# A change to a kernel

A Trainium2 kernel in Tile for eight cores. Each change is traced through the code before it is run; then its result is given, and at the end why.

## The inputs

From the reference program:

~~~python
D_MODEL = 1024
BATCH = 1
SEQ = 512
DEPTH = 1
D_MIX = D_MODEL
D_CONV = 512
N_CONV_GROUPS = 8
CONV_WIDTH = 3
N_HEADS = 8
HEAD_DIM = 64
D_ATTN = N_HEADS * HEAD_DIM
D_IN = 3 * D_CONV + 3 * D_ATTN
MOBA_BLOCK = 256
MOBA_TOPK = 3
Q_CHUNK = 64
N_GROUPS = 4
EXPERTS_PER_GROUP = 8
N_EXPERTS = N_GROUPS * EXPERTS_PER_GROUP
TOP_K_INNER = 2
D_EXPERT = 512
DISPATCH_BLOCK = 256
PLE_DIM = 256
LN_EPS = 1e-5
DEEPNORM_ALPHA = (2 * DEPTH) ** 0.25
DEEPNORM_BETA = (8 * DEPTH) ** -0.25
kernel_name = "hymba_conv_moba_hmoe_deepnorm"
_drawn_inputs = setup_float32
def setup_float32(seed: int = 0) -> dict:
    key = jax.random.key(0)
    ks = jax.random.split(key, 20)
    f32 = jnp.float32
    nrm = lambda k, shape, sc: jax.random.normal(k, shape, f32) * sc
    L = DEPTH
    return {
        "x": nrm(ks[0], (BATCH, SEQ, D_MODEL), 1.0),
        "p": nrm(ks[1], (DEPTH, BATCH, SEQ, PLE_DIM), 1.0),
        "w_in": nrm(ks[2], (L, D_MODEL, D_IN), D_MODEL ** -0.5),
        "w_conv": nrm(ks[3], (L, CONV_WIDTH, D_CONV), CONV_WIDTH ** -0.5),
        "w_out": nrm(ks[4], (L, D_MIX, D_MODEL), D_MIX ** -0.5 * DEEPNORM_BETA),
        "ln1_g": 1.0 + nrm(ks[5], (L, D_MODEL), 0.02),
        "ln1_b": nrm(ks[6], (L, D_MODEL), 0.02),
        "w_router_g": nrm(ks[7], (L, D_MODEL, N_GROUPS), D_MODEL ** -0.5),
        "b_router_g": nrm(ks[8], (L, N_GROUPS), 0.01),
        "w_router_e": nrm(ks[9], (L, D_MODEL, N_EXPERTS), D_MODEL ** -0.5),
        "b_router_e": nrm(ks[10], (L, N_EXPERTS), 0.01),
        "w_gate": nrm(ks[11], (L, N_EXPERTS, D_MODEL, D_EXPERT), D_MODEL ** -0.5),
        "w_up": nrm(ks[12], (L, N_EXPERTS, D_MODEL, D_EXPERT), D_MODEL ** -0.5),
        "w_down": nrm(ks[13], (L, N_EXPERTS, D_EXPERT, D_MODEL), D_EXPERT ** -0.5 * DEEPNORM_BETA),
        "w_ple_gate": nrm(ks[14], (L, D_MODEL, D_MODEL), D_MODEL ** -0.5),
        "w_ple_proj": nrm(ks[15], (L, PLE_DIM, D_MODEL), PLE_DIM ** -0.5 * DEEPNORM_BETA),
        "ln2_g": 1.0 + nrm(ks[16], (L, D_MODEL), 0.02),
        "ln2_b": nrm(ks[17], (L, D_MODEL), 0.02),
    }
def setup_float32(seed=0):
    import zlib
    import numpy as np
    out = dict(_drawn_inputs(seed))
    spreads = {}
    factors = {'b_router_g': 21.743, 'b_router_e': 8.0, 'ln2_g': 8.181, 'ln2_b': 8.22}
    for name, (base, spread) in spreads.items():
        noise = np.random.default_rng([zlib.crc32(name.encode()), seed]).standard_normal(out[name].shape)
        drawn = base * np.exp(spread * noise) if base else spread * noise
        out[name] = __import__('jax').numpy.asarray(drawn.astype(out[name].dtype))
    for name, factor in factors.items():
        out[name] = (out[name] * factor).astype(out[name].dtype)
    return out
def setup_inputs():
    return {k: jnp.asarray(v).astype(jnp.bfloat16) for k, v in setup_float32(0).items()}
~~~

## The kernel

This version passes the check below. Parts that the changes do not touch are left out, as marked.

~~~python
import math
import concourse.bass as bass
from concourse import mybir
from concourse.kernels.custom_comms.operand import DstId, get_peer_info, remote_transfer
from concourse.libnrt import ArmIdentity
BF = mybir.dt.bfloat16
F32 = mybir.dt.float32
I32 = mybir.dt.int32
U32 = mybir.dt.uint32
ALU = mybir.AluOpType
ACT = mybir.ActivationFunctionType
AX = mybir.AxisListType
G = [list(range(8))]
ALPHA = 2.0 ** 0.25
EPS = 1e-5
CAP = 64
DEPTH = 6
BATCH_A = 15
BATCH_B = 7
BATCH_C = 2
WARM_RS1 = 0
WARM_ROUTER = 3
WARM_WALL = 6
NEG = -1.0e30
CORES = ("core_a", "core_b", "hbm")
def input_shard_spec():
    return {
        "w_gate": (None, CORES, None, None),
        "w_up": (None, CORES, None, None),
        "w_down": (None, CORES, None, None),
        "w_ple_gate": (None, None, CORES),
        "w_ple_proj": (None, None, CORES),
    }
def kernel(tc, ins, outs):
# ... lines 35 to 40 left out
    def order(later, earlier, sync=False):
        later = getattr(later, "ins", later)
        earlier = getattr(earlier, "ins", earlier)
        cls = mybir.DependencyClass.Sync if sync else mybir.DependencyClass.NoSync
        tc.add_manual_dep(later, earlier.name, mybir.DependencyInfo(cls, mybir.DependencyReason.DATA), reason="order")
    with tc.sbuf_pool(name="big", bufs=1) as big, tc.sbuf_pool(name="wk", bufs=2) as wk:
        nc.scalar.preload_act_table_set("natural_log_exp_and_others")
        ones = big.tile([128, 128], BF, name="ones")
        nc.gpsimd.memset(ones[:], 1.0)
        ident = big.tile([128, 128], BF, name="ident")
        nc.gpsimd.affine_select(
            out=ident[:], in_=ones[:], pattern=[[-1, 128]], compare_op=ALU.is_equal, fill=0.0, base=0, channel_multiplier=1
        )
        zer = big.tile([128, 512], BF, name="zer")
        nc.vector.memset(zer[:], 0.0)
        cmask = big.tile([128, 128], BF, name="cmask")
        nc.gpsimd.affine_select(
            out=cmask[:], in_=zer[:, 0:128], pattern=[[-1, 128]], compare_op=ALU.is_ge, fill=NEG, base=0, channel_multiplier=1
        )
        triu = big.tile([128, 128], BF, name="triu")
        nc.gpsimd.affine_select(
            out=triu[:], in_=ones[:], pattern=[[1, 128]], compare_op=ALU.is_gt, fill=0.0, base=0, channel_multiplier=-1
        )
        iotas = big.tile([128, 64], BF, name="iotas")
        nc.gpsimd.iota(iotas[:], pattern=[[1, 64]], base=1, channel_multiplier=0, allow_small_or_imprecise_dtypes=True)
        hsel = big.tile([2, 128], BF, name="hsel")
        nc.gpsimd.affine_select(
            out=hsel[:].rearrange("h (g c) -> h g c", g=2),
            in_=ones[0:2, :].rearrange("h (g c) -> h g c", g=2),
            pattern=[[1, 2], [0, 64]],
            compare_op=ALU.is_equal,
            fill=0.0,
            base=0,
            channel_multiplier=-1,
        )
        iou = big.tile([64, 32], U32, name="iou")
        nc.gpsimd.iota(iou[:], pattern=[[1, 32]], base=0, channel_multiplier=0)
        pair = big.tile([128, 128], F32, name="pair")
        nc.vector.tensor_scalar(out=pair[:, 0:64], in0=ident[:, 0:64], scalar1=0.5, scalar2=None, op0=ALU.mult)
        nc.vector.scalar_tensor_tensor(
            out=pair[:, 0:64], in0=ident[:, 64:128], scalar=0.5, in1=pair[:, 0:64], op0=ALU.mult, op1=ALU.add
        )
        nc.vector.tensor_copy(out=pair[:, 64:128], in_=pair[:, 0:64])
        pairs = big.tile([128, 128], F32, name="pairs")
        nc.vector.tensor_copy(out=pairs[0:64, :], in_=pair[0:64, :])
        nc.vector.tensor_scalar(out=pairs[64:128, :], in0=pair[64:128, :], scalar1=-1.0, scalar2=None, op0=ALU.mult)
        sel = big.tile([128, 4, 64], BF, name="sel")
        nc.vector.memset(sel[:], 0.0)
        selr = big.tile([128, 16], F32, name="selr")
        nc.vector.tensor_reduce(
            out=selr[:], in_=ident[:].rearrange("p (r q) -> p q r", q=16), axis=AX.X, op=ALU.add
        )
        for t in range(4):
            nc.vector.tensor_copy(out=sel[:, t, t * 16 : t * 16 + 16], in_=selr[:])
        epst = big.tile([128, 1], F32, name="epst")
        nc.vector.memset(epst[:], EPS)
        lnat = big.tile([128, 1], F32, name="lnat")
        nc.vector.memset(lnat[:], math.log(ALPHA))
        def P(i):
            return tc.keep_in_program_order(i)
        def mm(*a, **k):
            return P(nc.tensor.matmul(*a, **k))
        def tr(*a, **k):
            return P(nc.tensor.transpose(*a, **k))
        part2 = big.tile([128, 4, 1024], BF, name="part2")
        xs = []
        for t in range(4):
            xt_ = big.tile([128, 1024], BF, name=f"x{t}", tag=f"x{t}")
            P(nc.sync.dma_start(out=xt_[:], in_=x[t * 128 : (t + 1) * 128, :]))
            xs.append(xt_)
        wi = big.tile([128, 8, 6, 64], BF, name="wi", tag="wi")
        w_in_v = w_in.rearrange("(k p) (s r c) -> p k s r c", p=128, s=6, r=8)
        for s in (3, 4, 5, 0, 2, 1):
            P(nc.sync.dma_start(out=wi[:, :, s, :], in_=w_in_v[:, :, s, bass.ds(pid, 1), :].squeeze(2)))
        wo = big.tile([128, 1024], BF, name="wo", tag="wo")
        w_out_v = w_out.rearrange("(g r c) d -> g r c d", g=2, r=8)
        for g in range(2):
            P(nc.sync.dma_start(out=wo[(1 - g) * 64 : (2 - g) * 64, :], in_=w_out_v[g, bass.ds(pid, 1), :, :].squeeze(0)))
        wcv = big.tile([128, 3], BF, name="wcv")
# ... lines 120 to 123 left out
        wcf = big.tile([128, 3], F32, name="wcf")
        nc.gpsimd.tensor_copy(out=wcf[0:64, :], in_=wcv[0:64, :])
        cdg = big.tile([128, 3, 64], BF, name="cdg")
        for j in range(3):
            nc.gpsimd.tensor_scalar(
                out=cdg[0:64, j, :],
                in0=ident[0:64, 0:64],
                scalar1=wcf[0:64, j : j + 1],
                scalar2=None,
                op0=ALU.mult,
            )
        gbr = big.tile([2, 4, 512], BF, name="gbr")
        for i, n in enumerate(("ln1_g", "ln1_b", "ln2_g", "ln2_b")):
            nc.gpsimd.dma_start(out=gbr[:, i, :], in_=ins[n][0].rearrange("(h d) -> h d", h=2))
        wre = big.tile([128, 2, 4, 32], BF, name="wre")
        wrg = big.tile([128, 2, 4, 4], BF, name="wrg")
# ... lines 140 to 142 left out
        wr = big.tile([128, 8, 40], BF, name="wr")
# ... lines 144 to 146 left out
        rb = big.tile([1, 40], BF, name="rb")
# ... lines 148 to 150 left out
        wga = big.tile([128, 4, 8, 512], BF, name="wga")
        wua = big.tile([128, 4, 8, 512], BF, name="wua")
        wda = big.tile([128, 4, 4, 1024], BF, name="wda")
        wg, wu, wd = ([w[:, e] for e in range(4)] for w in (wga, wua, wda))
        p_sb = big.tile([128, 4, 256], BF, name="p_sb")
        wpp = big.tile([128, 2, 128], BF, name="wpp")
        wpg = big.tile([128, 8, 128], BF, name="wpg")
        queue = []
        def pieces(tile_, src, n):
            k = tile_.shape[1]
            for i in range(n):
                sl = slice(i * k // n, (i + 1) * k // n)
                queue.append((tile_[:, sl, :], src[:, sl, :]))
        queue.append((wpp[:], ins["w_ple_proj"][0].rearrange("(p k) c -> p k c", k=2)))
# ... lines 165 to 171 left out
        for e in range(4):
            pieces(wg[e], ins["w_gate"][0, e].rearrange("(k p) f -> p k f", p=128), 4)
            pieces(wu[e], ins["w_up"][0, e].rearrange("(k p) f -> p k f", p=128), 4)
        for cs, n in ((slice(0, 512), 2), (slice(512, 768), 1), (slice(768, 1024), 1)):
            for e in range(4):
                src = ins["w_down"][0, e].rearrange("(k p) d -> p k d", p=128)
# ... lines 178 to 181 left out
        issued = []
        def weights(n, gate=None):
            for i in range(n):
                if not queue:
                    return
                dst, src = queue.pop(0)
                d = P(nc.sync.dma_start(out=dst, in_=src))
                if len(issued) >= DEPTH:
                    order(d, issued[-DEPTH], sync=True)
                if gate is not None and i == 0:
                    order(d, gate, sync=True)
                issued.append(d)
        weights(BATCH_A)
        pv_id = nc.vector.partition_id()
        pg_id = nc.gpsimd.partition_id()
        selx = big.tile([128, 4, 64], BF, name="selx")
# ... lines 198 to 200 left out
        xT = big.tile([128, 8, 512], BF, name="xT")
        qT = big.tile([64, 512], BF, name="qT")
        kT = big.tile([64, 512], BF, name="kT")
        v_sb = big.tile([128, 4, 64], BF, name="v_sb")
        mixT = big.tile([128, 512], BF, name="mixT")
        gb = {n: big.tile([128, 512], BF, name=n) for n in ("ln1_g", "ln1_b", "ln2_g", "ln2_b")}
        with tc.psum_pool(name="ps1", bufs=2) as ps:
            def warm1(n):
                wt = ps.tile([128, 512], F32, name="wt1", tag="po", bufs=1)
                for i in range(n):
                    mm(wt[:], lhsT=zer[:, 0:128], rhs=zer[:], start=(i == 0), stop=(i == n - 1))
            warm1(5)
            for t in range(4):
                pta = ps.tile([128, 5, 128], BF, name="xta", tag="tp")
                ptb = ps.tile([128, 3, 128], BF, name="xtb", tag="mm")
# ... lines 216 to 220 left out
            def project(outs_, k0, k1):
                for k in range(k0, k1):
                    for half, (ap, s) in enumerate(outs_):
                        mm(
                            ap[half * 64 : half * 64 + 64, :],
                            lhsT=wi[:, k, s, :],
                            rhs=xT[:, k, :],
                            start=(k == 0),
                            stop=(k == 7),
                        )
            pq = ps.tile([128, 512], F32, name="pq", tag="tp")
            pk = ps.tile([128, 512], F32, name="pk", tag="tp")
# ... lines 233 to 235 left out
            scA = ps.tile([128, 512], F32, name="scA", tag="scA", bufs=1)
            scB = ps.tile([128, 512], F32, name="scB", tag="scB", bufs=1)
            scC = ps.tile([128, 256], F32, name="scC", tag="scC", bufs=1)
            sc = [scB[:, 384:512], scC[:, :], scB[:, 0:384], scA[:, :]]
            pr, ri = [None] * 4, [None] * 4
            def scores(t):
                n = (t + 1) * 128
                mm(sc[t], lhsT=qT[:, t * 128 : n], rhs=kT[:, 0:n], start=True, stop=False)
                mm(sc[t][:, t * 128 : n], lhsT=ident[:], rhs=cmask[:], start=False, stop=True)
            nms = [wk.tile([128, 1], F32, name=f"nm{t}") for t in range(4)]
            def row_max(t):
                P(nc.vector.tensor_reduce(out=nms[t][:], in_=sc[t], axis=AX.X, op=ALU.max, negate=True))
            def softmax(t):
                pr[t] = big.tile([128, (t + 1) * 128], BF, name=f"pr{t}")
                rs = wk.tile([128, 1], F32, name=f"rs{t}")
                P(
                    nc.scalar.activation(
                        out=pr[t][:], in_=sc[t], func=ACT.Exp, bias=nms[t][:], scale=1.0, accum_out=rs[:]
                    )
                )
                r = wk.tile([128, 1], F32, name=f"ri{t}")
                P(nc.vector.reciprocal(out=r[:], in_=rs[:]))
                ri[t] = big.tile([128, 128], BF, name=f"dg{t}")
                P(nc.vector.tensor_scalar(out=ri[t][:], in0=ident[:], scalar1=r[:], scalar2=None, op0=ALU.mult))
            pTs_ = [None] * 4
            def probs_t(t, tag):
                ptp = ps.tile([128, 4, 128], F32, name="ptp", tag=tag, bufs=1 if tag == "scB" else 2)
                for kb in range(t + 1):
                    mm(ptp[:, kb, :], lhsT=pr[t][:, kb * 128 : (kb + 1) * 128], rhs=ri[t][:], start=True, stop=True)
                pT = big.tile([128, 4, 128], BF, name=f"pT{t}")
                if t < 1:
                    P(nc.vector.tensor_copy(out=pT[:, 0 : t + 1, :], in_=ptp[:, 0 : t + 1, :]))
                else:
                    P(nc.scalar.copy(out=pT[:, 0 : t + 1, :], in_=ptp[:, 0 : t + 1, :]))
                pTs_[t] = pT
            def values(t):
                n = (t + 1) * 128
                for kb in range(t + 1):
                    mm(
                        po[0:64, t * 128 : n],
                        lhsT=v_sb[:, kb, :],
                        rhs=pTs_[t][:, kb, :],
                        start=(kb == 0),
                        stop=(kb == t),
                    )
            pvT = ps.tile([128, 512], F32, name="pvT", tag="mm")
            pcb = ps.tile([128, 512], F32, name="pcb", tag="mm")
# ... lines 283 to 290 left out
            vT = big.tile([64, 512], BF, name="vT")
            P(nc.scalar.copy(out=vT[:], in_=pvT[0:64, :]))
            cbs = big.tile([128, 512], F32, name="cbs", tag="fc")
            P(nc.scalar.copy(out=cbs[64:128, :], in_=pcb[64:128, :]))
            pch = ps.tile([128, 512], F32, name="pch", tag="po", bufs=1)
            pcc = ps.tile([128, 512], F32, name="pcc", tag="tp")
# ... lines 297 to 299 left out
            ccs = big.tile([64, 512], F32, name="ccs", tag="fb")
            u = big.tile([64, 514], BF, name="u")
            nc.vector.memset(u[:, 0:2], 0.0)
            for g in range(2):
                cs = slice(g * 256, (g + 1) * 256)
                P(nc.scalar.copy(out=ccs[:, cs], in_=pcc[64:128, cs]))
                P(
                    nc.vector.tensor_tensor(
                        out=u[:, g * 256 + 2 : g * 256 + 258], in0=pch[0:64, cs], in1=ccs[:, cs], op=ALU.mult
                    )
                )
            pvt = ps.tile([128, 4, 64], BF, name="pvt", tag="scA", bufs=1)
# ... lines 312 to 317 left out
            yc = [ps.tile([128, 256], F32, name=f"yc{g}", tag=("scC", "tp")[g], bufs=(1, 2)[g]) for g in range(2)]
            for g in range(2):
                cs = slice(g * 256, (g + 1) * 256)
                for j in range(3):
                    mm(
# ... lines 323 to 328 left out
                P(
                    nc.vector.tensor_tensor(
                        out=mixT[64:128, cs], in0=yc[g][64:128, :], in1=cbs[64:128, cs], op=ALU.mult
                    )
                )
            po = ps.tile([128, 512], F32, name="po", tag="po", bufs=1)
            for t in (3, 2, 0, 1):
                values(t)
            for g in range(2):
                cs = slice(g * 256, (g + 1) * 256)
                P(nc.scalar.copy(out=mixT[0:64, cs], in_=po[0:64, cs]))
        ps_cm = tc.psum_pool(name="ps2", bufs=2, reuse_waits="tile")
        ps = ps_cm.__enter__()
        def warm(n, cols=512):
            if n == 0:
                return
            wt = ps.tile([128, 512], F32, name="wt", tag="b")
            for i in range(n):
                mm(wt[:, 0:cols], lhsT=zer[:, 0:128], rhs=zer[:, 0:cols], start=(i == 0), stop=(i == n - 1))
        part1 = big.tile([128, 4, 1024], BF, name="part1")
        rs1 = big.tile([128, 4, 1024], BF, name="rs1")
        for h in range(2):
            for t in range(4):
                if t < 2:
                    pm = ps.tile([128, 512], F32, name="pm", tag="b")
                else:
                    pm = ps.tile([128, 512], F32, name="pm", tag="c", bufs=3)
                mm(pm[:], lhsT=mixT[:, t * 128 : (t + 1) * 128], rhs=wo[:, h * 512 : (h + 1) * 512], start=True, stop=True)
                dst = part1[:, t, h * 512 : (h + 1) * 512]
                if t % 2 == 0:
                    last_pm = nc.vector.tensor_scalar(out=dst, in0=pm[:], scalar1=1.0 / ALPHA, scalar2=None, op0=ALU.mult)
                else:
                    last_pm = nc.scalar.mul(out=dst, in_=pm[:], mul=1.0 / ALPHA)
        PIECES1 = ((0, 0, 512), (1, 0, 256), (1, 256, 256))
        PIECES2 = ((0, 0, 512), (1, 0, 256), (1, 256, 128), (1, 384, 128))
        mark = big.tile([1, 8], F32, name="mark")
        marks = iter(range(8))
        def marker():
            i = next(marks)
            return P(nc.gpsimd.memset(mark[:, i : i + 1], 0.0))
        def send_partial(c, src, dst, i, piece):
            h, c0, n = piece
            return c.remote_dma_broadcast_einops(
                dst[:, :, h * 512 + c0 : h * 512 + c0 + n],
                src[:, :, h * 512 + c0 : h * 512 + c0 + n],
                remote_sem=c.sems[i],
                rearrange="R (S p) t c -> S (R p) t c",
                sizes={"t": 4, "p": 16},
            )
        def wait_partials(c, dst, i, piece, tot):
            h, c0, n = piece
            c.wait_inc(c.sems[i], tot, acquire=[dst[:, :, h * 512 + c0 : h * 512 + c0 + n]])
        def sum_partials(dst, piece, acc, start=False):
            h, c0, n = piece
            rows = slice(h * 64, (h + 1) * 64)
            for cs, z in acc:
                c1, c2 = max(c0, cs.start), min(c0 + n, cs.stop)
                for t in range(4 if c1 < c2 else 0):
                    mm(
                        z[rows, c1 - cs.start : c2 - cs.start],
                        lhsT=sel[:, t, :],
                        rhs=dst[:, t, h * 512 + c1 : h * 512 + c2],
                        start=(start and t == 0),
                        stop=(t == 3 and c2 == cs.stop),
                    )
        def layer_norm(z, g, b, dst, wa, wb):
            st = wk.tile([128, 4, 6], F32, name="st")
            for cs, t in z:
                for k in range(cs.start // 128, cs.stop // 128):
                    c1 = k * 128 - cs.start
                    P(nc.vector.bn_stats(out=st[:, k, :], in_=t[:, c1 : c1 + 128]))
            mv = wk.tile([128, 2], F32, name="mv")
            nc.vector.bn_aggr(out=mv[:], in_=st[:])
            pp = ps.tile([128, 3], F32, name="pp", tag="sm", bufs=1)
            warm(wa)
            mm(pp[:, 0:2], lhsT=pair[:], rhs=mv[:], start=True, stop=True)
            mm(pp[:, 2:3], lhsT=pairs[:], rhs=mv[:, 0:1], start=True, stop=True)
            warm(wb)
            ms = wk.tile([128, 3], F32, name="ms")
            nc.vector.tensor_copy(out=ms[:], in_=pp[:])
            var = wk.tile([128, 1], F32, name="var")
            nc.vector.scalar_tensor_tensor(
                out=var[:], in0=ms[:, 2:3], scalar=ms[:, 2:3], in1=ms[:, 1:2], op0=ALU.mult, op1=ALU.add
            )
            lv = wk.tile([128, 1], F32, name="lv")
            nc.scalar.activation(out=lv[:], in_=var[:], func=ACT.Ln, bias=epst[:], scale=ALPHA * ALPHA)
            rstd = wk.tile([128, 1], F32, name="rstd")
            nc.scalar.activation(out=rstd[:], in_=lv[:], func=ACT.Exp, scale=-0.5, bias=lnat[:])
            a = big.tile([128, 512], F32, name="za", tag="fa")
            for cs, t in z:
                nc.vector.scalar_tensor_tensor(
                    out=a[:, cs], in0=t[:], scalar=ms[:, 0:1], in1=g[:, cs], op0=ALU.subtract, op1=ALU.mult
                )
            for dc, cs in dst:
                nc.vector.scalar_tensor_tensor(
                    out=dc, in0=a[:, cs], scalar=rstd[:], in1=b[:, cs], op0=ALU.mult, op1=ALU.add
                )
            return a, rstd
        def broadcast_gb(i, n):
            pgb = ps.tile([128, 512], F32, name="pgb", tag="b")
            mm(pgb[:], lhsT=hsel[:], rhs=gbr[:, i, :], start=True, stop=True)
            if i == 0:
                nc.vector.tensor_copy(out=gb[n][:], in_=pgb[:])
            else:
                P(nc.scalar.copy(out=gb[n][:], in_=pgb[:]))
        def base(acc, rhs, rows=slice(0, 128), start=False):
            for cs, z in acc:
                mm(z[rows, :], lhsT=ident[:, 0 : rows.stop - rows.start], rhs=rhs[:, cs], start=start, stop=False)
        def accumulators(spec):
            return [(cs, ps.tile([128, cs.stop - cs.start], F32, name="acc", tag=g, bufs=n)) for cs, g, n in spec]
        ACC1 = ((slice(0, 256), "acc0", 1), (slice(256, 512), "acc1", 1))
        acc1 = accumulators(ACC1)
        with tc.collective(replica_groups=G, shared_outs=[rs1[:]], sems=len(PIECES1)) as c:
            tot = [send_partial(c, part1, rs1, i, piece) for i, piece in enumerate(PIECES1)]
            weights(BATCH_B, marker())
            for c0 in range(2):
                for t in range(4):
                    for h in range(2):
                        mm(
                            acc1[c0][1][h * 64 : (h + 1) * 64, :],
                            lhsT=selx[:, t, :],
                            rhs=xs[t][:, h * 512 + c0 * 256 : h * 512 + c0 * 256 + 256],
# ... lines 451 to 455 left out
            pTs = big.tile([128, 2, 4, 128], BF, name="pTs")
            pTp = ps.tile([128, 2, 4, 128], BF, name="pTp", tag="sm", bufs=1)
# ... lines 458 to 461 left out
            for i, piece in enumerate(PIECES1):
                wait_partials(c, rs1, i, piece, tot[i])
                sum_partials(rs1, piece, acc1)
        x1b = big.tile([128, 512], BF, name="x1b")
        ppj = ps.tile([128, 4, 128], F32, name="ppj", tag="c", bufs=3)
# ... lines 467 to 469 left out
        pjs = big.tile([128, 4, 128], F32, name="pjs", tag="fc")
        P(nc.scalar.mul(out=pjs[:], in_=ppj[:], mul=0.5 / ALPHA))
        a1, rstd1 = layer_norm(acc1, gb["ln1_g"], gb["ln1_b"], [(x1b[:], slice(0, 512))], 3, 2)
        broadcast_gb(2, "ln2_g")
        broadcast_gb(3, "ln2_b")
        every = big.tile([128, 2, 4, 512], BF, name="every", tag="wi")
        wall = big.tile([128, 4, 32], BF, name="wall")
        plr = big.tile([128, 8, 128], BF, name="plr")
# ... lines 478 to 481 left out
        for h in range(2):
            got = c.remote_dma_broadcast_einops(
                every[:, h, :, :],
                x1b[h * 64 : (h + 1) * 64, :],
                remote_sem=c.sems[(0, 3)[h]],
                repeat="R (t p) c -> S (R p) t c",
# ... lines 488 to 491 left out
        x1Tp = ps.tile([128, 4, 128], BF, name="x1Tp", tag="sm", bufs=1)
        x1v = x1b[:].rearrange("p (q j) -> p j q", j=4)
        for j in range(4):
            tr(x1Tp[:, j, :], x1v[:, j, :], ident[:])
        warm(2)
        x1To = big.tile([128, 4, 128], BF, name="x1To")
        nc.vector.tensor_copy(out=x1To[:], in_=x1Tp[:])
        pl = ps.tile([64, 40], F32, name="pl", tag="sm", bufs=1)
        mm(pl[:], lhsT=ones[0:1, 0:64], rhs=rb[:], start=True, stop=False)
        for k in range(8):
            h, j = k // 4, k % 4
            mm(pl[:], lhsT=x1To[:, j, h * 64 : (h + 1) * 64], rhs=wr[:, k, :], start=False, stop=(k == 7))
        gtop = big.tile([64, 8], F32, name="gtop")
        nc.vector.max(out=gtop[:], in_=pl[:, 32:40])
        ngm = big.tile([64, 1], F32, name="ngm")
        nc.vector.tensor_scalar(out=ngm[:], in0=gtop[:, 0:1], scalar1=-1.0, scalar2=None, op0=ALU.mult)
        ge = big.tile([64, 4], F32, name="ge")
        gs = big.tile([64, 1], F32, name="gs")
        nc.scalar.activation(out=ge[:], in_=pl[:, 32:36], func=ACT.Exp, bias=ngm[:], scale=1.0, accum_out=gs[:])
        gidx = big.tile([64, 8], U32, name="gidx")
        nc.vector.max_index(out=gidx[:], in_max=gtop[:], in_values=pl[:, 32:40])
        pen = big.tile([64, 4], F32, name="pen")
# ... lines 514 to 516 left out
        ml = big.tile([64, 4, 8], F32, name="ml")
        nc.vector.scalar_tensor_tensor(
# ... lines 519 to 521 left out
            in1=pl[:, 0:32].rearrange("p (g e) -> p g e", g=4),
            op0=ALU.mult,
            op1=ALU.add,
        )
        mlf = ml[:].rearrange("p g e -> p (g e)")
        etop = big.tile([64, 8], F32, name="etop")
        nc.vector.max(out=etop[:], in_=mlf)
        eidx = big.tile([64, 8], U32, name="eidx")
        nc.vector.max_index(out=eidx[:], in_max=etop[:], in_values=mlf)
        e2 = big.tile([64, 1], F32, name="e2")
        e2i = nc.scalar.activation(out=e2[:], in_=etop[:, 0:1], func=ACT.Exp, bias=etop[:, 1:2], scale=-1.0)
        eq = big.tile([64, 2, 32], F32, name="eq")
# ... lines 534 to 539 left out
        dn = big.tile([64, 1], F32, name="dn")
        gate_op = nc.vector.tensor_scalar(out=dn[:], in0=e2[:], scalar1=1.0, scalar2=gs[:], op0=ALU.add, op1=ALU.mult)
        wt1 = big.tile([64, 32], F32, name="wt1")
        nc.vector.scalar_tensor_tensor(
            out=wt1[:], in0=eq[:, 1], scalar=e2[:], in1=eq[:, 0], op0=ALU.mult, op1=ALU.add
        )
        rdn = big.tile([64, 1], F32, name="rdn")
        nc.vector.reciprocal(out=rdn[:], in_=dn[:])
        wtok = big.tile([64, 32], BF, name="wtok")
        wtok_op = nc.vector.tensor_scalar(out=wtok[:], in0=wt1[:], scalar1=rdn[:], scalar2=None, op0=ALU.mult)
        n = c.remote_dma_broadcast_einops(
            wall[:],
# ... lines 552 to 558 left out
        def wait_tokens(h):
            c.wait_inc(c.sems[(0, 3)[h]], tot[h], acquire=[every[:, h, :, :]])
        x1T = xT
        def transpose_tokens(h, g):
            pt = ps.tile([128, 4, 256], BF, name="x1tp", tag="cb"[h], bufs=(3, 2)[h])
            for t in range(2):
                src = every[:, h, g * 2 + t, :].rearrange("p (q j) -> p j q", j=4)
                for j in range(4):
                    tr(pt[:, j, t * 128 : (t + 1) * 128], src[:, j, :], ident[:])
            eng = nc.vector.tensor_copy if (h, g) == (1, 0) else nc.scalar.copy
            return P(eng(out=x1T[:, h * 4 : h * 4 + 4, g * 256 : (g + 1) * 256], in_=pt[:]))
        pgt = ps.tile([128, 4, 128], F32, name="pgt", tag="acc0", bufs=1)
        def ple_gate(t):
            for k in range(8):
                mm(
                    pgt[:, t, :],
                    lhsT=x1T[:, k, t * 128 : (t + 1) * 128],
                    rhs=wpg[:, k, :],
                    start=(k == 0),
                    stop=(k == 7),
                )
# ... lines 580 to 587 left out
        mask = big.tile([128, 4, 4], BF, name="mask")
        nc.vector.tensor_scalar(
            out=mask[:], in0=wall[:, :, bass.ds(pv_id * 4, 4)], scalar1=0.0, scalar2=None, op0=ALU.is_gt
        )
        wsel = big.tile([128, 4, 4], F32, name="wsel")
        nc.gpsimd.tensor_scalar(
            out=wsel[:], in0=wall[:, :, bass.ds(pg_id * 4, 4)], scalar1=1.0 / ALPHA, scalar2=None, op0=ALU.mult
        )
        ppos = ps.tile([128, 4, 4], F32, name="ppos", tag="sm", bufs=1)
        mm(ppos[:], lhsT=triu[:], rhs=mask[:], start=True, stop=False)
        for t in range(3):
            mm(
# ... lines 600 to 605 left out
        sb = big.tile([128, 16], BF, name="sb")
        maskf = mask[:].rearrange("p t e -> p (t e)")
        pposf = ppos[:].rearrange("p t e -> p (t e)")
        nc.vector.scalar_tensor_tensor(out=sb[:], in0=pposf, scalar=1.0, in1=maskf, op0=ALU.add, op1=ALU.mult)
        ple_gate(1)
        ple_gate(2)
        ple_gate(3)
        order(nc.scalar.preload_act_table_set("silu_and_others"), ev3)
        slot = big.tile([128, 16], F32, name="slot")
        cmx = big.tile([1, 1], F32, name="cmx")
        cnt = big.tile([1, 1], I32, name="cnt")
        def dispatch():
            disp = big.tile([128, 4, 256], BF, name="disp", tag="x0")
            for g in range(2):
                P(
                    nc.vector.tensor_tensor(
                        out=disp[:, :, g * 128 : (g + 1) * 128].rearrange("p t (e s) -> p t e s", e=2),
                        in0=iotas[:].unsqueeze(1).unsqueeze(1).broadcast_to([128, 4, 2, 64]),
                        in1=sb[:]
                        .rearrange("p (t e) -> p t e", t=4)[:, :, g * 2 : g * 2 + 2]
                        .unsqueeze(3)
                        .broadcast_to([128, 4, 2, 64]),
                        op=ALU.is_equal,
                    )
                )
            dw = big.tile([128, 4, 256], BF, name="dw", tag="x1")
            nc.gpsimd.tensor_tensor(
                out=dw[:].rearrange("p t (e s) -> p (t e) s", e=4),
                in0=disp[:].rearrange("p t (e s) -> p (t e) s", e=4),
                in1=wsel[:].rearrange("p t e -> p (t e)").unsqueeze(2).broadcast_to([128, 16, 64]),
                op=ALU.mult,
            )
            return disp, dw
        def combine_weights(dw, cw):
            cwp = ps.tile([128, 2, 4, 128], BF, name="cwp", tag="sm", bufs=1)
            for pr_ in range(2):
                for t in range(4):
                    tr(cwp[:, pr_, t, :], dw[:, t, pr_ * 128 : (pr_ + 1) * 128], ident[:])
            nc.vector.tensor_copy(out=cw[:], in_=cwp[:])
        disp, dw = dispatch()
        nc.vector.scalar_tensor_tensor(out=slot[:], in0=pposf, scalar=1.0, in1=maskf, op0=ALU.add, op1=ALU.mult)
        mall = big.tile([128, 4, 32], BF, name="mall")
        nc.vector.tensor_scalar(out=mall[:], in0=wall[:], scalar1=0.0, scalar2=None, op0=ALU.is_gt)
        xe = part1[:, 0:2, :].rearrange("p a (k s) -> p (a k) s", s=256)
        pls = big.tile([128, 4, 128], BF, name="pls")
        hid = big.tile([128, 4, 4, 64], BF, name="hid")
        cw = big.tile([128, 2, 4, 128], BF, name="cw")
        def experts():
            for g in range(2):
                for kk in range(2):
                    pg = ps.tile([128, 4, 128], F32, name="pg", tag="c", bufs=3)
# ... lines 657 to 671 left out
                if g == 0:
                    sgm = big.tile([128, 4, 128], F32, name="sgm", tag="fb")
                    P(nc.scalar.activation(out=sgm[:], in_=pgt[:], func=ACT.Tanh, scale=0.5))
            P(
                nc.vector.scalar_tensor_tensor(
                    out=pls[:], in0=sgm[:], scalar=1.0, in1=pjs[:], op0=ALU.add, op1=ALU.mult
                )
            )
# ... lines 680 to 686 left out
            for e in range(4):
                pgu = ps.tile([128, 2, 4, 64], F32, name="pgu", tag="b")
# ... lines 689 to 698 left out
                sg = wk.tile([128, 4, 64], F32, name="sg")
                nc.scalar.activation(out=sg[:], in_=pgu[:, 0], func=ACT.Silu)
                nc.vector.tensor_tensor(out=hid[:, e], in0=sg[:], in1=pgu[:, 1], op=ALU.mult)
                if e == 0:
                    combine_weights(dw, cw)
            return n_ple
        ysb = part1[:, 2:4, :]
        def down(pr_, cs):
            n = cs.stop - cs.start
            py = ps.tile([128, 512], F32, name="py", tag="c", bufs=3)
            for j in range(2):
                for f in range(4):
                    mm(
                        py[j * 64 : (j + 1) * 64, 0:n],
                        lhsT=hid[:, pr_ * 2 + j, f, :],
                        rhs=wd[pr_ * 2 + j][:, f, cs],
                        start=(f == 0),
                        stop=(f == 3),
                    )
            if pr_ == 0:
                P(nc.vector.tensor_copy(out=ysb[:, pr_, cs], in_=py[:, 0:n]))
            else:
                P(nc.scalar.copy(out=ysb[:, pr_, cs], in_=py[:, 0:n]))
        n_ple = experts()
        x1f = big.tile([128, 512], F32, name="x1f", tag="wo")
        P(nc.gpsimd.tensor_scalar(out=x1f[:], in0=a1[:], scalar1=rstd1[:], scalar2=None, op0=ALU.mult))
        P(nc.gpsimd.tensor_tensor(out=x1f[:], in0=x1f[:], in1=gb["ln1_b"][:], op=ALU.add))
        rlo = big.tile([128, 512], BF, name="rlo")
        P(nc.gpsimd.tensor_tensor(out=rlo[:], in0=x1f[:], in1=x1b[:], op=ALU.subtract))
        c.wait_inc(c.sems[2], n_ple, acquire=[plr[0:64]])
        cc_.__exit__(None, None, None)
        ACC2 = ((slice(0, 256), "acc0", 1), (slice(256, 384), "acc1", 1), (slice(384, 512), "b", 2))
        acc2 = accumulators(ACC2[0:2])
        with tc.collective(replica_groups=G, shared_outs=[rs1[:]], sems=len(PIECES2)) as c:
            tot = []
            def columns(i):
                h, c0, n = PIECES2[i]
                return slice(h * 512 + c0, h * 512 + c0 + n), n
            def downs(c0, c1):
                for pr_ in range(2):
                    down(pr_, slice(c0, c1))
            def combine(i):
                cs, n = columns(i)
                for t in range(4):
                    if t < 2:
                        pc = ps.tile([128, 512], F32, name="pc", tag="b")
                    else:
                        pc = ps.tile([128, 512], F32, name="pc", tag="c", bufs=3)
                    for pr_ in range(2):
                        mm(pc[:, 0:n], lhsT=cw[:, pr_, t, :], rhs=ysb[:, pr_, cs], start=(pr_ == 0), stop=(pr_ == 1))
                    if t % 2 == 1:
                        ev = P(nc.scalar.copy(out=part2[:, t, cs], in_=pc[:, 0:n]))
                    else:
                        P(nc.vector.tensor_copy(out=part2[:, t, cs], in_=pc[:, 0:n]))
                tot.append(send_partial(c, part2, rs1, i, PIECES2[i]))
                return ev
            downs(0, 512)
            def base_plr(acc):
                for g in range(2):
                    half = plr[:, g * 4 : g * 4 + 4, :].rearrange("p r c -> p (r c)")
                    base(acc, half, slice(g * 64, (g + 1) * 64), start=True)
            base_plr(acc2)
            combine(0)
            downs(512, 768)
            base(acc2, x1b[:])
            combine(1)
            downs(768, 1024)
            base(acc2, rlo[:])
            combine(2)
            ev = combine(3)
            order(nc.scalar.preload_act_table_set("natural_log_exp_and_others"), ev)
            pcnt = ps.tile([128, 32], F32, name="pcnt", tag="sm", bufs=1)
            for t in range(4):
                mm(pcnt[:], lhsT=ones[:], rhs=mall[:, t, :], start=(t == 0), stop=(t == 3))
            nc.vector.tensor_reduce(out=cmx[:], in_=pcnt[0:1, :], axis=AX.X, op=ALU.max)
            nc.vector.tensor_copy(out=cnt[:], in_=cmx[:])
            last = accumulators(ACC2[2:])
            base_plr(last)
            base(last, x1b[:])
            base(last, rlo[:])
            acc2 += last
            for i, piece in enumerate(PIECES2):
                wait_partials(c, rs1, i, piece, tot[i])
                sum_partials(rs1, piece, acc2)
        def residual_norm(z):
            ob = [big.tile([128, 256], BF, name=f"ob{c}") for c in range(2)]
            dst = [(ob[c][:], slice(c * 256, (c + 1) * 256)) for c in range(2)]
            layer_norm(z, gb["ln2_g"], gb["ln2_b"], dst, 0, 0)
            return ob
        fin = part1
        OUT_PIECES = ((0, 0, 0, 2), (0, 0, 2, 2), (1, 0, 0, 4), (0, 256, 0, 4), (1, 256, 0, 4))
        def write_out():
            for h, c0, t0, nt in OUT_PIECES:
                ts, cs = slice(t0, t0 + nt), slice(h * 512 + c0, h * 512 + c0 + 256)
                nc.sync.dma_start(out=out[0].rearrange("(t q) d -> q t d", q=128)[:, ts, cs], in_=fin[:, ts, cs])
        def rank_of(arm):
            return arm.logical % 8
        by_logical = {}
        for k in range(512):
            a = ArmIdentity(k, n=512)
            by_logical[(a.node_id_4, a.logical)] = a
        def route(arm):
            home = by_logical[(arm.node_id_4, arm.logical - rank_of(arm))]
            return get_peer_info(arm.pa, home.pa)
        ob = residual_norm(acc2)
        with tc.collective(replica_groups=G, shared_outs=[part1[:]], sems=len(OUT_PIECES) + 1) as c:
            for arm in tc.SwitchCoreId([mybir.EngineType.Pool], n=512):
                to = route(arm)
                r = rank_of(arm)
                engines = [i for i in range(16) if to.peer_dma_mask >> i & 1]
                for g, (h, c0, t0, nt) in enumerate(OUT_PIECES):
                    n = len(engines) // nt
                    c.remote_dma_fused(
                        [
                            remote_transfer(
                                dst_ids=[DstId(rid=to.peer_routing_id, pnc=to.peer_pid)],
                                dma_engine_mask=sum(1 << k for k in engines[i * n : (i + 1) * n]),
                                remote_sem=c.sems[g].sem,
                                src=ob[c0 // 256][h * 64 + t * 16 : h * 64 + t * 16 + 16, :],
                                dst=fin[r * 16 : (r + 1) * 16, t, h * 512 + c0 : h * 512 + c0 + 256],
                            )
                            for i, t in enumerate(range(t0, t0 + nt))
                        ]
                    )
                if r == 0:
                    senders = [by_logical[(arm.node_id_4, arm.logical + r)] for r in range(8)]
                    for g, (h, c0, t0, nt) in enumerate(OUT_PIECES):
                        c.wait_inc(
                            c.sems[g],
                            sum(bin(route(a).peer_dma_mask).count("1") for a in senders),
                            acquire=[part1[:, t0 : t0 + nt, h * 512 + c0 : h * 512 + c0 + 256]],
                        )
            passed = c.remote_sem_update_broadcast(c.sems[-1]).ins
            c.wait_inc(c.sems[-1], passed.remote_sem_inc(), acquire=[every[:]], block_collective=True)
            write_out()
        nmax = nc.values_load(cnt[:, :], min_val=0, max_val=512)
        with tc.If(nmax > CAP):
            nc.vector.memset(part2[:], 0.0)
            with tc.For_i(0, (nmax - 1) // CAP, 1):
                nc.vector.tensor_scalar(out=slot[:], in0=slot[:], scalar1=-float(CAP), scalar2=None, op0=ALU.add)
                nc.vector.tensor_copy(out=sb[:], in_=slot[:])
                disp2, dw2 = dispatch()
                cw2 = big.tile([128, 4, 2, 128], BF, name="cw2", tag="x2")
                cwp2 = ps.tile([128, 2, 4, 128], BF, name="cwp2", tag="sm", bufs=1)
                for pr_ in range(2):
                    for t in range(4):
                        tr(cwp2[:, pr_, t, :], dw2[:, t, pr_ * 128 : (pr_ + 1) * 128], ident[:])
                nc.vector.tensor_copy(out=cw2[:].rearrange("p t a q -> p a t q"), in_=cwp2[:])
                hid2 = big.tile([128, 4, 4, 64], BF, name="hid2", tag="x3")
                for h in range(2):
                    with tc.For_i(0, 4, 1) as j:
                        pg = ps.tile([128, 256], F32, name="pg2", tag="c", bufs=3)
                        for t in range(4):
                            mm(
                                pg[:],
                                lhsT=every[:, h, t, bass.ds(j * 128, 128)],
                                rhs=disp2[:, t, :],
                                start=(t == 0),
                                stop=(t == 3),
                            )
                        nc.vector.tensor_copy(out=xe[:, bass.ds(j + h * 4, 1), :].squeeze(1), in_=pg[:])
                with tc.For_i(0, 4, 1) as e:
                    with tc.For_i(0, 4, 1) as f:
                        pgu = ps.tile([128, 2, 64], F32, name="pgu2", tag="b")
                        for j, w in ((0, wga), (1, wua)):
                            for k in range(8):
                                mm(
                                    pgu[:, j, :],
                                    lhsT=w[:, bass.ds(e, 1), k, bass.ds(f * 128, 128)].squeeze(1),
                                    rhs=xe[:, k, bass.ds(e * 64, 64)],
                                    start=(k == 0),
                                    stop=(k == 7),
                                )
                        sg = wk.tile([128, 64], F32, name="sg2")
                        nc.scalar.activation(out=sg[:], in_=pgu[:, 0, :], func=ACT.Exp, scale=-1.0)
                        nc.vector.tensor_scalar(out=sg[:], in0=sg[:], scalar1=1.0, scalar2=None, op0=ALU.add)
                        nc.vector.reciprocal(out=sg[:], in_=sg[:])
                        nc.vector.tensor_tensor(out=sg[:], in0=sg[:], in1=pgu[:, 0, :], op=ALU.mult)
                        nc.vector.tensor_tensor(
                            out=hid2[:, bass.ds(e, 1), bass.ds(f, 1), :].rearrange("p a b c -> p (a b c)"),
                            in0=sg[:],
                            in1=pgu[:, 1, :],
                            op=ALU.mult,
                        )
                ysb2 = xe[:, 0:4, :].rearrange("p (a k) s -> p a (k s)", a=2)
                for h in range(2):
                    for pr_ in range(2):
                        py = ps.tile([128, 512], F32, name="py2", tag="c", bufs=3)
# ... lines 887 to 896 left out
                    with tc.For_i(0, 4, 1) as t:
                        pc = ps.tile([128, 512], F32, name="pc2", tag="c", bufs=3)
# ... lines 899 to 909 left out
            with tc.collective(replica_groups=G, shared_outs=[every[:]], sems=1) as c:
# ... lines 911 to 917 left out
                c.wait_inc(c.sems[0], n, acquire=[every[:]])
            acc3 = accumulators([(cs, "c", 3) for cs, _, _ in ACC2])
            for piece in PIECES1:
                sum_partials(sums, piece, acc3, start=True)
            z3 = []
            for (cs, z), (_, more) in zip(acc2, acc3):
                z3.append((cs, big.tile([128, cs.stop - cs.start], F32, name=f"z3{cs.start}")))
# ... lines 925 to 927 left out
            with tc.collective(replica_groups=G, shared_outs=[part1[:]], sems=1) as c:
# ... lines 929 to 940 left out
                write_out()
        ps_cm.__exit__(None, None, None)
~~~

## The check

Each version is built for the chip and then run in the instruction-level simulator with its race detector on. The run must end, and the outputs must be finite and agree with the reference within bounds. A version can fail by a data race, a semaphore race, a deadlock, NaN or inf, wrong values, a read of memory that it has not written, or a refusal by the build. The simulator fills memory that was never written with NaN and refuses most reads of bytes that still belong to an earlier tile. Tile gives a tile its slot at its first write; tiles of one tag take their slots in the order in which the code first writes them, while other ready work may be reordered; a deadlock over slots is found when the kernel is built.

## Change 1, to the kernel above

~~~diff
--- before.py
+++ after.py
@@ -81,9 +81,9 @@
             out=pair[:, 0:64], in0=ident[:, 64:128], scalar=0.5, in1=pair[:, 0:64], op0=ALU.mult, op1=ALU.add
         )
         nc.vector.tensor_copy(out=pair[:, 64:128], in_=pair[:, 0:64])
-        pairs = big.tile([128, 128], F32, name="pairs")
-        nc.vector.tensor_copy(out=pairs[0:64, :], in_=pair[0:64, :])
-        nc.vector.tensor_scalar(out=pairs[64:128, :], in0=pair[64:128, :], scalar1=-1.0, scalar2=None, op0=ALU.mult)
+        sgn = big.tile([128, 1], F32, name="sgn")
+        nc.vector.memset(sgn[0:64], 1.0)
+        nc.vector.memset(sgn[64:128], -1.0)
         sel = big.tile([128, 4, 64], BF, name="sel")
         nc.vector.memset(sel[:], 0.0)
         selr = big.tile([128, 16], F32, name="selr")
@@ -397,12 +397,12 @@
                 for k in range(cs.start // 128, cs.stop // 128):
                     c1 = k * 128 - cs.start
                     P(nc.vector.bn_stats(out=st[:, k, :], in_=t[:, c1 : c1 + 128]))
-            mv = wk.tile([128, 2], F32, name="mv")
-            nc.vector.bn_aggr(out=mv[:], in_=st[:])
-            pp = ps.tile([128, 3], F32, name="pp", tag="sm", bufs=1)
+            mv = wk.tile([128, 3], F32, name="mv")
+            nc.vector.bn_aggr(out=mv[:, 0:2], in_=st[:])
+            nc.vector.tensor_tensor(out=mv[:, 2:3], in0=mv[:, 0:1], in1=sgn[:], op=ALU.mult)
+            pp = ps.tile([128, 3], F32, name="pp", tag="b")
             warm(wa)
-            mm(pp[:, 0:2], lhsT=pair[:], rhs=mv[:], start=True, stop=True)
-            mm(pp[:, 2:3], lhsT=pairs[:], rhs=mv[:, 0:1], start=True, stop=True)
+            mm(pp[:], lhsT=pair[:], rhs=mv[:], start=True, stop=True)
             warm(wb)
             ms = wk.tile([128, 3], F32, name="ms")
             nc.vector.tensor_copy(out=ms[:], in_=pp[:])
@@ -727,8 +727,8 @@
         P(nc.gpsimd.tensor_tensor(out=rlo[:], in0=x1f[:], in1=x1b[:], op=ALU.subtract))
         c.wait_inc(c.sems[2], n_ple, acquire=[plr[0:64]])
         cc_.__exit__(None, None, None)
-        ACC2 = ((slice(0, 256), "acc0", 1), (slice(256, 384), "acc1", 1), (slice(384, 512), "b", 2))
-        acc2 = accumulators(ACC2[0:2])
+        ACC2 = ((slice(0, 256), "acc0", 1), (slice(256, 384), "acc1", 1), (slice(384, 512), "sm", 1))
+        acc2 = accumulators(ACC2)
         with tc.collective(replica_groups=G, shared_outs=[rs1[:]], sems=len(PIECES2)) as c:
             tot = []
             def columns(i):
@@ -767,16 +767,11 @@
             combine(2)
             ev = combine(3)
             order(nc.scalar.preload_act_table_set("natural_log_exp_and_others"), ev)
-            pcnt = ps.tile([128, 32], F32, name="pcnt", tag="sm", bufs=1)
+            pcnt = ps.tile([128, 32], F32, name="pcnt", tag="b")
             for t in range(4):
                 mm(pcnt[:], lhsT=ones[:], rhs=mall[:, t, :], start=(t == 0), stop=(t == 3))
             nc.vector.tensor_reduce(out=cmx[:], in_=pcnt[0:1, :], axis=AX.X, op=ALU.max)
             nc.vector.tensor_copy(out=cnt[:], in_=cmx[:])
-            last = accumulators(ACC2[2:])
-            base_plr(last)
-            base(last, x1b[:])
-            base(last, rlo[:])
-            acc2 += last
             for i, piece in enumerate(PIECES2):
                 wait_partials(c, rs1, i, piece, tot[i])
                 sum_partials(rs1, piece, acc2)
@@ -839,7 +834,7 @@
                 nc.vector.tensor_copy(out=sb[:], in_=slot[:])
                 disp2, dw2 = dispatch()
                 cw2 = big.tile([128, 4, 2, 128], BF, name="cw2", tag="x2")
-                cwp2 = ps.tile([128, 2, 4, 128], BF, name="cwp2", tag="sm", bufs=1)
+                cwp2 = ps.tile([128, 2, 4, 128], BF, name="cwp2", tag="b")
                 for pr_ in range(2):
                     for t in range(4):
                         tr(cwp2[:, pr_, t, :], dw2[:, t, pr_ * 128 : (pr_ + 1) * 128], ident[:])
~~~

### Trace

1. Hunks in order.
 - Setup: `pairs` [128,128] F32 is removed. `sgn` [128,1] F32 is added, written by two VectorE memsets (rows 0–63 get 1.0, rows 64–127 get -1.0).
 - `layer_norm`: `mv` grows from 2 to 3 columns. `bn_aggr` writes columns 0:2 and a VectorE product writes column 2. `pp` moves from tag "sm" (1 slot) to "b" (2 slots). Two matmuls become one of 3 columns.
 - `ACC2`: the third entry (384–512) moves from "b" to "sm", and all three accumulators are made at once.
 - Tail of the second exchange: `pcnt` moves from "sm" to "b", and the `last` block goes.
 - Overflow branch: `cwp2` moves from "sm" to "b".

2. Is `sgn` fully written under its own name before it is read? `memset(sgn[0:64], 1.0)` and `memset(sgn[64:128], -1.0)` cover 128 rows, starting at partitions 0 and 64. The pool is `big`, one slot, a new tag, and nothing rewrites it. The read is in `layer_norm`, later in the code, so Tile records a read after both writes. Default one-dimension slicing is already used on `plr[0:64]`.

3. Is the new VectorE product legal? `tensor_tensor(out=mv[:, 2:3], in0=mv[:, 0:1], in1=sgn[:], op=ALU.mult)` has three [128,1] F32 operands in SBUF, all starting at partition 0. The Trainium skill's VectorE page warns that two SBUF inputs starting in different quadrants can hang with a later instruction; here both start in quadrant 0. The same page warns that a following VectorE read may see stale data without a wait. `bn_aggr` writes `mv[:, 0:2]` and the product reads `mv[:, 0:1]` of the same tile, so Tile puts a dependency there and the semaphore with it.

4. Are all three columns of `mv` present when the matmul reads them? Columns 0 and 1 come from `bn_aggr`, column 2 from the product. `mm(pp[:], lhsT=pair[:], rhs=mv[:], ...)` depends on both. `mv` has two `wk` slots and is used once per norm, so the second call does not disturb the first's data.

5. Does the one matmul give the old numbers? Formerly column 2 was Σ_k pairs[k,m]·mean[k], with pairs[k,m] = pair[k,m] for k<64 and -pair[k,m] for k≥64. Now it is Σ_k pair[k,m]·(sgn[k]·mean[k]). For m=5: 0.5·mean[5] − 0.5·mean[69] in both. Multiplying by ±1 is exact. Columns 0 and 1 use the same stationary operand as before. `var` reads `ms[:, 2:3]` squared plus `ms[:, 1:2]`, unchanged. A [128,3] F32 output is 12 bytes in one bank, with `start=True`, so no older partial sum is added.

6. Bank total of the second pool: b 2, c 3, sm 1, acc0 1, acc1 1 = 8 banks, the same set of tags and slot counts. Each request keeps the tag's count: `pp`, `pcnt`, `cwp2` on "b" take the pool's 2, and the `ACC2` entry names "sm" with 1. `cwp2` is 2·4·128 BF = 2048 bytes, exactly one bank.

7. Can `pp` on "b" lock against the warm-up tiles inside the same function? `pp = ps.tile(...)` comes before `warm(wa)`, but the slot is taken at first write. First call, wa=3, wb=2: first writes run `wt` (slot A), `pp` (slot B), second `wt` (slot A, once the first three matmuls finish). Then `pgb` of `broadcast_gb(2, ...)` needs a slot: A frees after the second `wt`'s matmuls, B after `tensor_copy(out=ms[:], in_=pp[:])`. That copy needs only `pp`. Each tenant is released without needing a later "b" tile, so no cycle forms. Earlier "b" tenants, such as `pm` for t<2, are drained by copies into `part1`.

8. Does the emptied "sm" leave a gap or a clash in the first half? Its order there is now `pTp`, `x1Tp`, `pl`, `ppos`, `cwp`, each with readers preceding the next in program order. Removing `pp` from that line removes a wait, not a reader: `x1Tp` still waits for the release of `pTp`. Lines 458–461, which read `pTp`, are left out.

9. When does the new "sm" accumulator first get written, and is the bank free? The first write is `base_plr(acc2)`, after `downs(0, 512)`. The previous tenant is `cwp`, written at e==0 in `experts()` and released after `tensor_copy(out=cw[:], in_=cwp[:])`. Before it, `ppos` is read by the `sb` and `slot` operations on VectorE, neither of which depends on the accumulator. The experts body is partly left out; the printed lines show no other holder of "sm".

10. After that, "sm" is held to the end of the overflow branch, which reads it at `zip(acc2, acc3)`. Who still asks for "sm" meanwhile? `pcnt` and `cwp2` were the later printed askers and both now sit on "b"; `pp` of the second norm too. Had any stayed, it would wait on a tile whose release lies after it. None printed remains. Lines 887–896, 899–909, 911–917, 925–927 and 929–940 are left out and not guessed at.

11. Are the contributions to columns 384–512 each added once? `base_plr(acc2)`: rows 0–63 and 64–127, `start=True` each, distinct quadrants, so neither clears the other's bits. Then `base(acc2, x1b[:])` and `base(acc2, rlo[:])` with `start=False`. The removed block did the same three, and it is gone, so no double add. In `sum_partials`, piece 0 covers row half 0, 384:512, at z columns 0:128; pieces 1 and 2 give c1≥c2 for this accumulator and are skipped; piece 3 gives c1=384, c2=512 into rows 64–127. Complete.

12. Are `plr`, `x1b`, `rlo` ready at the earlier place? `c.wait_inc(c.sems[2], n_ple, acquire=[plr[0:64]])` precedes `base_plr`, which already fed the first two accumulators from the same tile; `rlo` is a Tile-tracked read, before `combine(2)`. The moved matmuls need nothing newer. The removed block carried no explicit wait.

13. "b" in the second exchange: `combine(0..3)` uses it for t=0 and 1, two slots, evacuated by a VectorE and a ScalarE copy. `pcnt` follows `combine(3)`, takes the slot of a drained `pc`, and is released by `tensor_reduce`. Then `pp` with wa=wb=0 takes a slot. Formerly one slot stayed with the accumulator; now both rotate freely.

14. Overflow branch: `cwp2` on "b" is copied to `cw2` before `pgu2`, also "b", is needed inside the nested loops. `acc2` sits in acc0, acc1, sm and is read by the `zip(acc2, acc3)`; no printed tile there uses those tags. `acc3` keeps tag "c" with three tiles for three slots.

15. SBUF: `pairs` cost 512 bytes per partition; `sgn` needs 4 bytes plus padding, and `mv` 4 more. No growth of note.

16. Weighing: the riskiest new access is the long-held accumulator in the single "sm" slot; it is closed by `pcnt = ps.tile([128, 32], F32, name="pcnt", tag="b")` and the same move for `cwp2` and `pp`. The next is `pp` among the `wt` tiles, closed by its own `ms` copy. Arithmetic is equal. The forecast is that the version passes, with left-out lines as the remaining doubt.

Verdict before the run: it passes the check (chance of passing: 90 in 100).

### Result

The version passed the check.

## Why change 1 passed

A near version deadlocked:

~~~text
concourse.bass_interp.DeadlockException: Deadlock detected!
Tile cwp2_4319 (needed by I-4279, BassTileLoopBlock from kernel.py::832) is waiting for a slot of tag 'sm' of pool 'ps2' (bufs=1); all of that tag's slots are held by acc_1168.
If the tiles on a line above must be live at the same time, raise bufs= for their tag or give some of them another tag.
Core 0, ins I-4485, InstRemoteDMABroadcastHostgenTriggerAnt from kernel.py::905 deadlocked waiting for instruction I-4346, InstMatmult from kernel.py::102 to complete in instruction I-4485
[cut]
~~~

From that version to this one:

~~~diff
--- before.py
+++ after.py
@@ -835,5 +835,5 @@
                 disp2, dw2 = dispatch()
                 cw2 = big.tile([128, 4, 2, 128], BF, name="cw2", tag="x2")
-                cwp2 = ps.tile([128, 2, 4, 128], BF, name="cwp2", tag="sm", bufs=1)
+                cwp2 = ps.tile([128, 2, 4, 128], BF, name="cwp2", tag="b")
                 for pr_ in range(2):
                     for t in range(4):
~~~

The place most easily broken is the single "sm" slot. The change makes the 384–512 accumulator one of its tenants (`(slice(384, 512), "sm", 1)`), first written by `base_plr(acc2)` and still read at `zip(acc2, acc3)` inside the overflow branch. Any tile of that tag first written between those points would wait for a release that comes after it.

The near version shows this. It kept `cwp2` on "sm" with `bufs=1`, and the message says `cwp2_4319` waits for a slot of 'sm' while "all of that tag's slots are held by acc_1168". The only differing line is the tag of `cwp2`; with `tag="b"` the run passes. That `acc_1168` is the 384–512 accumulator follows from `ACC2`, its only entry on "sm".

On "b" the request can be met: `pc`, `pcnt` and the second norm's `pp` are all read out by copies or a reduce before the branch, and `cwp2` is itself drained by the copy into `cw2` before `pgu2` asks. The same hazard would hold for `pcnt` and `pp`, which this change also moves to "b" (not run separately).

The deciding rule, that a tag's tiles share its slots and a slot returns only after the holder's last access, comes from the message and the Tile rules.

On a chip. No chip run of this version is shown, and a pass in the simulator leaves that open.

The trace in hindsight. The forecast was right. Step 10 decided it: it lists `pcnt`, `cwp2` and the second norm's `pp` as the later askers for "sm" and finds all three moved; steps 9 and 14 close the entry and the branch. The near run confirms the hazard that step 10 named for `cwp2`.

Step 11 is right in "pieces 1 and 2 give c1≥c2 for this accumulator and are skipped; piece 3 gives c1=384, c2=512". In `PIECES2` piece 1 is (1, 0, 256): c1=384, c2=256, skipped. Piece 2 is (1, 256, 128): c1=384, c2=384, skipped. Piece 3 (1, 384, 128) gives 384 and 512. Those numbers hold.

Steps 8, 9, 10 and 14 leaned on left-out lines; the pass settles that these hold no blocking "sm" request.

To carry over. When a long-lived PSUM accumulator moves into a one-slot tag, list every tile of that tag first written between the accumulator's first write and its last read or, where that read is in a branch such as the overflow branch, the end of that branch, and check that each has left the tag.
